# A change to a kernel

A Trainium2 kernel in Tile. Each change is traced through the code before it is run; then its result is given, and at the end why.

## The inputs

From the reference program:

~~~python
D_MODEL = 2048
BATCH = 1
SEQ = 512
DEPTH = 1
N_META = 16
CONV_K = 4
GDN_HEADS = 8
GDN_DK = 128
GDN_DV = 128
GDN_CHUNK = 64
GLA_HEADS = 4
GLA_DK = 128
GLA_DV = 256
GLA_CHUNK = 16
GLA_GATE_RANK = 16
GLA_GATE_NORMALIZER = 16.0
GDN_QK = GDN_HEADS * GDN_DK
GDN_V = GDN_HEADS * GDN_DV
GLA_QK = GLA_HEADS * GLA_DK
GLA_V = GLA_HEADS * GLA_DV
MIX_WIDTH = GDN_V + GLA_V
D_FF = -(-8 * D_MODEL // (3 * 256)) * 256
IN_SPLITS = (2 * GDN_QK + GDN_V, GDN_V, GDN_HEADS, GDN_HEADS, GLA_QK, GLA_QK, GLA_V, GLA_V, GLA_GATE_RANK)
D_IN = sum(IN_SPLITS)
IN_OFFSETS = tuple(int(i) for i in np.cumsum(IN_SPLITS)[:-1])
NORM_EPS = 1e-6
kernel_name = "hybrid_gdn_gla_meta_block"
_first_inputs = setup_inputs
_narrow_inputs = setup_inputs
~~~

The reference program's inputs, by name, type and shape:

~~~text
x: float32 [1, 512, 2048]
meta_tokens: float32 [16, 2048]
attn_norm_w: float32 [1, 2048]
w_in: float32 [1, 2048, 7200]
gdn_conv_w: float32 [1, 4, 3072]
gdn_a_log: float32 [1, 8]
gdn_dt_bias: float32 [1, 8]
gdn_norm_w: float32 [1, 128]
gla_gate_w2: float32 [1, 16, 512]
gla_gate_b: float32 [1, 512]
gla_norm_w: float32 [1, 256]
w_out: float32 [1, 2048, 2048]
ffn_norm_w: float32 [1, 2048]
w_gate: float32 [1, 2048, 5632]
w_up: float32 [1, 2048, 5632]
w_down: float32 [1, 5632, 2048]
final_norm_w: float32 [2048]
~~~

## The kernel

This version passes the check below. Parts that the changes do not touch are left out, as marked.

~~~python
import math
from contextlib import ExitStack
import concourse.bass as bass
import concourse.tile as tile
from concourse import mybir
from concourse.masks import make_identity
from concourse._compat import with_exitstack
F32 = mybir.dt.float32
F32R = mybir.dt.float32r
I32 = mybir.dt.int32
AF = mybir.ActivationFunctionType
ALU = mybir.AluOpType
AX = mybir.AxisListType.X
PSUM = bass.MemoryType.PSUM
DRAM = bass.MemoryType.DRAM
P = 128
D = 2048
KT = D // P
NM = 16
T = 512
NT = T // P
L = NM + T
HL = L // 2
DFF = 5632
EPS = 1e-6
GH, DK = 8, 128
LH = 4
O_Q, O_K, O_V, O_Z, O_A = 0, 1024, 2048, 3072, 4096
O_LQ, O_LK, O_LV, O_LR, O_LO = 4112, 4624, 5136, 6160, 7184
NCH = 5
AR = 21
TB = 11
RAW = 2
WB = 3
DMA_NS = (500, 3500)
SEM_NS = 200
WARM = 9
ORDER = "q0 k0 a0 v0 q1 k1 v1 q2 k2 v2 q3 k3 v3 Q0 V0 V1 Q1 V2 V3 z0 z1 z2 z3 R0 R1 R2 R3"
ZC = 1
EAGER = 1
LATE = 3
SPARE = 2
LIM = 6500
SP_CONV = 2
SP_GLA = 2
SQ = 1
SG = 1
INV = 2
PTB = 8
UB = 3
T4 = 2
N2S = 24
KBLK = (12, 12, 10, 6, 4)
CS = [NM] + [P] * 4
CO = [0] + [NM + P * i for i in range(4)]
class Clock:
    now = 0.0
    last = None
    dma = 0.0
    chain = 0.0
class Paced:
    def __init__(self, eng, clock, fixed, rate):
        self.eng, self.clock, self.fixed, self.rate = eng, clock, fixed, rate
        self.end = 0.0
    def __getattr__(self, name):
        f, ck = getattr(self.eng, name), self.clock
        def issue(*args, **kw):
            out = kw.get("out", args[0] if args else None)
            if name == "dma_start":
                ck.dma = max(ck.dma + DMA_NS[0], ck.chain + DMA_NS[1])
            elif self.rate is None:
                n = math.prod(out.shape[1:])
                cost = n / 2.4 * (1 if kw.get("rhs", out).dtype == F32R else 4) + 4
                ck.now += cost
                ck.chain = max(ck.chain, ck.now) + SEM_NS
# ... lines 76 to 87 left out
):
    nc = tc.nc
    clock = Clock()
    V, A, G, PE, SP = (Paced(*a) for a in (
        (nc.vector, clock, 80, 0.96), (nc.scalar, clock, 170, 1.4), (nc.gpsimd, clock, 200, 0.8),
        (nc.tensor, clock, 0, None), (nc.sync, clock, 0, 1.0)))
    mm = PE.matmul
    LN_EXP = "natural_log_exp_and_others"
    def pool(stack, name, **kw):
        return stack.enter_context(tc.tile_pool(name=name, bufs=kw.pop("bufs", 1), **kw))
    const = pool(ctx, "const")
    wp = pool(ctx, "wp")
    psD = pool(ctx, "psD", bufs=4, space=PSUM)
    psM = pool(ctx, "psM", bufs=4, space=PSUM)
    dram = pool(ctx, "dram", bufs=2, space=DRAM)
    sMx, sAr, sNB, sNA = ExitStack(), ExitStack(), ExitStack(), ExitStack()
    mx = pool(sMx, "mx")
    ar = pool(sAr, "ar", bufs=AR)
    npB = pool(sNB, "npB")
    npA = pool(sNA, "npA", side="right")
    def pd(name):
        return psD.tile([P, 512], F32, name=name, tag="d")
    def pm(name):
        return psM.tile([P, 512], F32, name=name, tag="m")
    live, promised = [0], [0]
    def ta(name, w=L):
        live[0] += 1
        return ar.tile([P, 536], F32, name=name, tag="a")[:, 0:w]
    def tb(name, dt=F32):
        return mx.tile([P, 2, P], dt, name=name, tag="b", bufs=TB)
    def two(ap):
        return ap.rearrange("p (h c) -> p h c", h=2)
    def flat(ap):
        return ap.rearrange("p a b -> p (a b)")
    tasks = []
    def tick():
        for t in list(tasks):
            if max(V.end, A.end) > clock.now + LIM:
                break
            if t[1] <= clock.now:
                step(t)
        clock.chain = clock.now
    def step(t):
        clock.chain = clock.now
        clock.dma = 0.0
        t[1] = math.inf
        try:
            t[1] = (next(t[0]) or 0) + max(clock.chain, clock.dma)
        except StopIteration:
            tasks.remove(t)
    def spawn(gen):
        tasks.append([gen, 0])
    def drain():
        while tasks:
            clock.now += 500
            tick()
    def need(ok):
        stop = clock.now + 1e6
        while not ok():
            assert clock.now < stop
            clock.now += 200
            tick()
    hooks = []
    flags = set()
    def until(f):
        while f not in flags:
            yield
    def free(n):
        live[0] -= n
    def room(n, spare):
        while live[0] + n > AR - spare:
            yield
    def room_now(n):
        promised[0] -= n
        need(lambda: live[0] + n <= AR)
    held = {}
    def acquire(tag, n=1):
        while held.get(tag, 0) >= n:
            yield
        held[tag] = held.get(tag, 0) + 1
    def release(tag):
        held[tag] -= 1
    granules = []
    state = {"dma": 0, "split": 0}
    def grow(i):
        while len(granules) <= i and jobs:
            next_job()
    def fetch(i, eng=A):
        grow(i)
        while state["dma"] <= min(i, len(granules) - 1):
            g = granules[state["dma"]]
            g["raw"] = wp.tile([P, g["kk"], g["cols"]], F32, name="raw", tag="raw", bufs=RAW)
            for ap, c in g["loads"]:
                eng.dma_start(out=g["raw"][:, :, c:c + ap.shape[-1]], in_=ap)
            state["dma"] += 1
    def split(i):
        grow(i)
        while state["split"] <= min(i, len(granules) - 1):
            fetch(state["split"])
            g = granules[state["split"]]
            state["split"] += 1
            raw = g.pop("raw")
            if "split" in g:
                g["w"] = g["split"](raw)
                continue
            last_split()
            h = wp.tile([P, g["kk"], g["cols"]], F32R, name="wh", tag="wh", bufs=WB)
            l = wp.tile([P, g["kk"], g["cols"]], F32R, name="wl", tag="wl", bufs=WB)
            A.copy(out=h, in_=raw)
            V.tensor_tensor(out=l, in0=raw, in1=h.bitcast(F32), op=ALU.subtract)
            g["w"] = (h, l)
    def run_granules(a, b):
        for i in range(a, b):
            g = granules[i]
            split(i + WB - 2)
            fetch(i + WB + RAW - 2)
            for n, u in enumerate(g["units"]):
                u(*g["w"])
                clock.chain = clock.now
                if n == (5 if hooks else 0):
                    split(i + WB - 1)
                if hooks:
                    hooks.pop(0)()
                else:
                    tick()
            split(i + WB - 1)
            g.pop("w", None)
            if g["after"]:
                g["after"]()
    A.preload_act_table_set(LN_EXP)
    ident = const.tile([P, P], F32, name="ident")
    make_identity(nc, ident)
    onesR = const.tile([P, P], F32R, name="onesR")
    ones = onesR.bitcast(F32)
    one_c = const.tile([P, 1], F32, name="one_c")
    V.memset(one_c, 1.0)
    V.tensor_copy(out=onesR, in_=one_c.to_broadcast([P, P]))
    eps_c = const.tile([P, 1], F32, name="eps_c")
    V.memset(eps_c, EPS)
    eps_q = const.tile([P, 1], F32, name="eps_q")
    V.memset(eps_q, EPS * DK)
    colA = const.tile([P, P], F32, name="colA")
    colB = const.tile([P, 8], F32, name="colB")
    rowsA, rowsB = mx.tile([P, P], F32, name="rowsA"), tb("rowsB")
    rowsB = flat(rowsB)[:, 0:P]
    mt = [mx.tile([P, 4, 2, P], F32, name="nt", tag="nt", bufs=2).rearrange("p a b c -> p (a b c)") for _ in range(2)]
    A.dma_start(out=rowsA[96:112], in_=attn_w.rearrange("o (r c) -> (o r) c", c=P))
    A.dma_start(out=rowsA[112:128], in_=ffn_w.rearrange("o (r c) -> (o r) c", c=P))
    A.dma_start(out=rowsA[0:96], in_=conv_w.rearrange("o i (t c) -> (o i t) c", c=P))
    for g in range(2):
        A.dma_start(out=mt[g][0:NM], in_=meta[:, 1024 * g:1024 * g + 1024])
# ... lines 239 to 241 left out
    tri = mx.tile([P, P], F32, name="tri")
    suR = mx.tile([P, P], F32R, name="suR")
    su = suR.bitcast(F32)
    hi64 = mx.tile([P, 1], F32, name="hi64")
    rowm = mx.tile([P, NCH], F32, name="rowm")
    bd32 = mx.tile([P, P], F32, name="bd32")
    lm = {s: mx.tile([P, 64], F32, name=f"lm{s}") for s in (1, 2, 4, 8, 16, 32, 64)}
    alog_b = mx.tile([P, GH], F32, name="alog_b")
    dtb_b = mx.tile([P, GH], F32, name="dtb_b")
    z64 = mx.tile([P, 2, P], F32, name="z64")
    z128 = mx.tile([P, 2, P], F32, name="z128")
    idd = dram.tile([33, 32], F32, name="idd", tag="idd", bufs=1)
    ntms = [mx.tile([32, 2, 32], F32, name=f"ntm{i}") for i in range(2)]
# ... lines 255 to 266 left out
        def blocks(dst, step, w):
            n, m = dst.shape[1:]
            G.affine_select(out=dst, in_=ones[:, 0:n * m].rearrange("p (n m) -> p n m", m=m),
                            pattern=[[-step, n], [0, m]], compare_op=ALU.is_ge, fill=0.0, base=0, channel_multiplier=1)
            G.affine_select(out=dst, in_=dst, pattern=[[step, n], [0, m]], compare_op=ALU.is_ge, fill=0.0,
                            base=w - 1, channel_multiplier=-1)
# ... lines 273 to 278 left out
        SP.dma_start(out=rowsB[0:1], in_=gdn_w)
        SP.dma_start(out=rowsB[1:3], in_=gla_w.rearrange("o (r c) -> (o r) c", c=P))
        SP.dma_start(out=rowsB[3:7], in_=gate_b.rearrange("o (r c) -> (o r) c", c=P))
        SP.dma_start(out=alog_b, in_=a_log[0].partition_broadcast(P))
        SP.dma_start(out=dtb_b, in_=dt_bias[0].partition_broadcast(P))
        SP.dma_start(out=idd[0:32, :], in_=ident[0:32, 0:32])
        SP.dma_start(out=idd[32:33, :], in_=ident[64:65, 0:32])
# ... lines 286 to 288 left out
        V.tensor_copy(out=colB, in_=cps[:, 0:8])
        flags.add("consts")
    def rstd_of(dst, ssq, n):
        A.activation(out=dst, in_=ssq, func=AF.Ln, bias=eps_c[0:ssq.shape[0]], scale=1.0 / n)
        A.activation(out=dst, in_=dst, func=AF.Exp, scale=-0.5)
    def row_bcast(*jobs):
        for _, cols, dg in jobs:
            n, t = cols.shape
            V.tensor_tensor(out=dg[0:n, 0:t * n].rearrange("p (t n) -> p t n", n=n),
                            in0=ident[0:n, None, 0:n].to_broadcast([n, t, n]),
                            in1=cols.unsqueeze(2).to_broadcast([n, t, n]), op=ALU.mult)
        yield
        for dst, cols, dg in jobs:
            n, t = cols.shape
            ps = pm("rb")
            mm(out=ps[:, 0:t * n], lhsT=ones[0:n, :], rhs=dg[0:n, 0:t * n], start=True, stop=True)
            V.tensor_copy(out=dst, in_=ps[:, 0:t * n])
    nA = [npA.tile([P, 8, L], F32R, name=f"nA{i}") for i in range(2)]
    nB = [npB.tile([P, 8, L], F32R, name=f"nB{i}") for i in range(2)]
    def nk(k):
        return [(nA if k < 8 else nB)[i][:, k % 8, :] for i in range(2)]
    R1 = const.tile([P, L], F32, name="R1")
    xv = x.rearrange("b (t p) d -> p (b t) d", p=P)
    ssq = const.tile([P, NT, 4], F32, name="ssq")
    ssm4 = const.tile([NM, 4], F32, name="ssm4")
    ssm = const.tile([NM, 1], F32, name="ssm")
    rs4 = const.tile([P, NT], F32, name="rs4")
    xq = [[ta(f"x{g}_{t}", 512) for t in range(NT)] for g in range(4)]
    def load_x(g):
        for t in range(NT):
            SP.dma_start(out=xq[g][t], in_=xv[:, t, 512 * g:512 * g + 512])
    def n_meta():
        mps = pm("mps")
        for k in range(KT):
            PE.transpose(out=mps[:, NM * k:NM * k + NM], in_=mt[k // 8][0:NM, P * (k % 8):P * (k % 8) + P],
                         identity=ident[0:NM, 0:NM])
        mtmp = flat(tb("mtmp")).rearrange("p (k c) -> p k c", c=NM)
        V.tensor_tensor(out=mtmp, in0=mps[:, 0:256].rearrange("p (k c) -> p k c", c=NM),
                        in1=aw.unsqueeze(2).to_broadcast([P, KT, NM]), op=ALU.mult)
        for i, n in enumerate((nA, nB)):
            A.copy(out=n[0][:, :, 0:NM], in_=mtmp[:, 8 * i:8 * i + 8, :])
            V.tensor_tensor(out=n[1][:, :, 0:NM], in0=mtmp[:, 8 * i:8 * i + 8, :],
                            in1=n[0][:, :, 0:NM].bitcast(F32), op=ALU.subtract)
    n_done = [0]
    def n_tile(k):
        ps = pm("xT")
        for t in range(NT):
            PE.transpose(out=ps[:, P * t:P * t + P], in_=xq[k // 4][t][:, P * (k % 4):P * (k % 4) + P],
                         identity=ident)
        h, l = nk(k)
        A.activation(out=h[:, NM:L], in_=ps, func=AF.Copy, scale=aw[:, k:k + 1])
        V.scalar_tensor_tensor(out=l[:, NM:L], in0=ps, scalar=aw[:, k:k + 1], in1=h[:, NM:L].bitcast(F32),
                               op0=ALU.mult, op1=ALU.subtract)
        n_done[0] = k + 1
    def junk():
        return mx.tile([P, L], F32, name="sg1", tag="sg1", bufs=SG)[:, 0:512]
    def x_sq(g, t):
        A.activation(out=junk(), in_=xq[g][t], func=AF.Square, accum_out=ssq[:, t, g:g + 1])
    def m_sq(g):
        A.activation(out=junk()[0:NM], in_=mt[g // 2][0:NM, 512 * (g % 2):512 * (g % 2) + 512], func=AF.Square,
                     accum_out=ssm4[:, g:g + 1])
    def t_norm():
        V.tensor_reduce(out=rs4, in_=ssq, axis=AX, op=ALU.add)
        V.tensor_reduce(out=ssm, in_=ssm4, axis=AX, op=ALU.add)
        rstd_of(rs4, rs4, D)
        rstd_of(ssm, ssm, D)
        yield
        yield from row_bcast((R1[:, 0:NM], ssm, mx.tile([P, L], F32, name="dg", tag="sg1", bufs=SG)),
                             (R1[:, NM:L], rs4, mx.tile([P, L], F32, name="dg", tag="sq", bufs=SQ)))
        flags.add("R1")
    w_in_v = w_in[0].rearrange("(k p) c -> p k c", p=P)
    def job(loads, evac, full=True, cols=256, mw=P, kk=4, after=None, mid=None, begin=None, hv=None):
        nct = max(1, cols // P)
        hv = hv or ([(0, HL), (HL, L)] if full else [(NM, L)])
# ... lines 363 to 386 left out
    def r1_evac(dst):
        def ev(ct, ps, a, b):
            V.tensor_tensor(out=dst[ct][:, a:b], in0=ps, in1=R1[0:ps.shape[0], a:b], op=ALU.mult)
        return ev
    tokc = mx.tile([P, NCH, 32], F32, name="tokc")
    gT = mx.tile([P, NCH, GH], F32, name="gT")
    gTH = mx.tile([P, NCH, GH], F32R, name="gTH")
    gTL = mx.tile([P, NCH, GH], F32R, name="gTL")
    bT = mx.tile([P, NCH, GH], F32, name="bT")
    t1 = mx.tile([P, NCH, GH], F32, name="t1")
    t2 = mx.tile([P, NCH, GH], F32, name="t2")
    nea = mx.tile([P, GH], F32, name="nea")
    exg = mx.tile([P, 3, NCH, GH], F32, name="exg")
    neg_egc = mx.tile([P, NCH, GH], F32, name="neg_egc")
    abT = mx.tile([64, L], F32, name="abT")
    def ab_job():
        hv = [(0, HL), (HL, L)]
        bank = []
        def split_ab(raw):
            w = wp.tile([P, 8, 64], F32R, name="wab", tag="wh", bufs=WB)
            A.copy(out=w[:, :, 0:32], in_=raw)
            V.tensor_tensor(out=w[:, :, 32:64], in0=raw, in1=w[:, :, 0:32].bitcast(F32), op=ALU.subtract)
            return (w,)
        def unit(k):
            def f(w):
                if k == 0:
                    bank.extend(pd("dn") for _ in hv)
                n_h, n_l = nk(k)
                for rows, mov, first in ((32, n_l, False), (64, n_h, False)) if k else ((64, n_h, True), (32, n_l, False)):
                    for ps, (a, b) in zip(bank, hv):
                        mm(out=ps[0:rows, 0:HL], lhsT=w[:, k % 8, 0:rows], rhs=mov[:, a:b], start=first,
                           stop=(k == KT - 1 and rows == 64))
                if k == KT - 1:
                    for ps, (a, b) in zip(bank, hv):
                        V.tensor_tensor(out=abT[:, a:b], in0=ps[0:64, 0:HL], in1=R1[0:64, a:b], op=ALU.mult)
                    spawn(t_ab())
# ... lines 423 to 430 left out
        ps = pm("abt")
# ... lines 432 to 435 left out
        V.tensor_copy(out=tokc[0:NM, 0, :], in_=halves[0:NM, 0, 0:32])
        V.tensor_copy(out=tokc[:, 1:NCH, :], in_=halves[:, 1:NCH, 0:32])
        V.tensor_tensor(out=tokc[0:NM, 0, :], in0=tokc[0:NM, 0, :], in1=halves[0:NM, 0, 32:64], op=ALU.add)
        V.tensor_tensor(out=tokc[:, 1:NCH, :], in0=tokc[:, 1:NCH, :], in1=halves[:, 1:NCH, 32:64], op=ALU.add)
        bc = lambda ap: ap[:, None, :].to_broadcast([P, NCH, GH])
        V.tensor_tensor(out=t1, in0=tokc[:, :, 16:24], in1=bc(dtb_b), op=ALU.add)
        yield
        A.activation(out=t2, in_=t1, func=AF.Abs)
        A.activation(out=t2, in_=t2, func=AF.Exp, scale=-1.0)
        A.activation(out=t2, in_=t2, func=AF.Ln, bias=one_c)
        A.activation(out=nea, in_=alog_b, func=AF.Exp)
        A.activation(out=bT, in_=tokc[:, :, 24:32], func=AF.Exp, scale=-1.0)
        yield
        V.scalar_tensor_tensor(out=t1, in0=t1, scalar=0.0, in1=t2, op0=ALU.max, op1=ALU.add)
        V.scalar_tensor_tensor(out=t1, in0=t1, scalar=-1.0, in1=bc(nea), op0=ALU.mult, op1=ALU.mult)
        V.tensor_tensor(out=gT, in0=t1, in1=rowm.unsqueeze(2).to_broadcast([P, NCH, GH]), op=ALU.mult)
        V.tensor_scalar(out=bT, in0=bT, scalar1=1.0, scalar2=None, op0=ALU.add)
        V.reciprocal(out=bT, in_=bT)
        V.tensor_copy(out=gTH, in_=gT)
        V.tensor_tensor(out=gTL, in0=gT, in1=gTH.bitcast(F32), op=ALU.subtract)
        yield
        ps = pm("gc")
        for i, m in enumerate((tri, su, ones)):
            mm(out=ps[:, 40 * i:40 * i + 40], lhsT=m, rhs=flat(gT), start=True, stop=True)
        A.activation(out=exg.rearrange("p i c h -> p (i c h)"), in_=ps[:, 0:120], func=AF.Exp)
        V.tensor_scalar(out=neg_egc, in0=exg[:, 0], scalar1=-1.0, scalar2=None, op0=ALU.mult)
        flags.add("ab")
    OM = [None] * 16
    mixd = dram.tile([KT, P, T], F32, name="mixd", tag="mixd", bufs=1)
    def sigmoid(dst, src):
        A.activation(out=dst, in_=src, func=AF.Exp, scale=-1.0)
        A.activation(out=dst, in_=dst, func=AF.Ln, bias=one_c)
        A.activation(out=dst, in_=dst, func=AF.Exp, scale=-1.0)
    def t_silu(t, w):
        yield from acquire("sg1", SG)
        sg = mx.tile([P, L], F32, name="sg1", tag="sg1", bufs=SG)[:, 0:w]
        sigmoid(sg, t)
        yield
        V.tensor_tensor(out=t, in0=t, in1=sg, op=ALU.mult)
        release("sg1")
    def squares(t, w):
        sH = mx.tile([P, L], F32R, name="sqH", tag="sqH", bufs=SQ)[:, 0:w]
        sL = mx.tile([P, L], F32R, name="sqL", tag="sqL", bufs=SQ)[:, 0:w]
        sq = mx.tile([P, L], F32, name="sq", tag="sq", bufs=SQ)[:, 0:w]
        A.activation(out=sq, in_=t, func=AF.Square)
        A.copy(out=sH, in_=sq)
        V.tensor_tensor(out=sL, in0=sq, in1=sH.bitcast(F32), op=ALU.subtract)
        return sq, (sH, sL)
    pres = {}
    def gdn_job(j, gi):
        def begin():
            room_now(2)
            pres[j, gi] = [ta("pre", L + 3) for _ in range(2)]
            for p_ in pres[j, gi]:
                G.memset(p_[:, 0:3], 0.0)
        def ev(ct, ps, a, b):
            V.tensor_tensor(out=pres[j, gi][ct][:, 3 + a:3 + b], in0=ps, in1=R1[:, a:b], op=ALU.mult)
        hv = ((NM - 4, 270), (270, L)) if gi == 0 else None
        job([((O_Q, O_K, O_V)[gi] + 256 * j, 256, 0)], ev, begin=begin, hv=hv,
            after=lambda: flags.add(("pre", j, gi)))
# ... lines 496 to 504 left out
        A.activation(out=acc, in_=pre[:, o:L], func=AF.Copy, scale=colA[:, t:t + 1])
# ... lines 506 to 531 left out
    def blk(ap, odd):
        return ap.rearrange("p h (a b c) -> p h a b c", a=2, b=2)[:, :, :, odd, :]
    def t_pair(j):
# ... lines 535 to 544 left out
        dn = dram.tile([34, 32, 32], F32, name="dn", tag="dn")
        dy = dram.tile([34, 33, 32], F32, name="dy", tag="dy")
        yield from acquire("nt", 2)
        nt = mx.tile([P, 4, 2, P], F32, name="nt", tag="nt", bufs=2)
        ntm = ntms[j % 2]
        PTs = []
        def decays(c):
            n = CS[c]
            g2 = []
            for gx in (gTH, gTL):
                t = tb("g2", F32R)
                G.tensor_tensor(out=t[0:n, :, 0:n], in0=tri[0:n, None, 0:n].to_broadcast([n, 2, n]),
                                in1=gx[0:n, c, hs:hs + 2].bitcast(F32).unsqueeze(2).to_broadcast([n, 2, n]),
                                op=ALU.mult)
                g2.append(t)
            return g2
        g2 = decays(0)
        yield
        for c in range(NCH):
# ... lines 564 to 595 left out
            if c > 0:
                pt = mx.tile([P, 2, P], F32, name="pt", tag="pt", bufs=PTB)
# ... lines 598 to 610 left out
        bl = mx.tile([102, 32, 32], F32, name="bl", tag="bl")
        y = mx.tile([102, 11, 32], F32, name="y", tag="y")
        tmp = mx.tile([102, 128], F32, name="tmp", tag="tmp")
# ... lines 614 to 634 left out
        yc = mx.tile([P, 8, 32], F32, name="yc", tag="yc")
        xc = mx.tile([P, 8, 32], F32, name="xc", tag="xc")
        ym = mx.tile([32, 2, 32], F32, name="ym", tag="ym")
        for b in range(4):
            SP.dma_start(out=yc[32 * b:32 * b + 32], in_=dy[8 * b:8 * b + 8, 0:32].rearrange("x s c -> s x c"))
        SP.dma_start(out=ym, in_=dy[32:34, 0:32].rearrange("x s c -> s x c"))
        yield
        V.transpose(out=flat(xc), in_=flat(yc))
        bdv = bd32.rearrange("p (a b) -> p a b", b=32)
        S = mx.tile([P, 2, P], F32, name="S", tag="S")
        ready = {}
        def prepare(c):
            n, o = CS[c], CO[c]
            if c > 0:
                i = c - 1
                yx = mx.tile([P, 2, 320], F32, name="yx", tag="yx", bufs=2)
# ... lines 651 to 730 left out
        def t_prepare():
            for h in range(2):
                yield from until(("conv", j, 2, h))
            for c in range(NCH):
                if c > 1:
                    yield from until(("scanned", j, c - 2))
                yield from prepare(c)
                yield
                if c == NCH - 1:
                    free(2)
                flags.add(("prepared", j, c))
# ... lines 742 to 757 left out
        ps = None
# ... lines 759 to 775 left out
    def gate_job(base, j, **kw):
        def begin():
            room_now(2)
            zss[base, j] = [ta("zt", T) for _ in range(2)]
        def ev(ct, ps, a, b):
            V.tensor_tensor(out=zss[base, j][ct], in0=ps, in1=R1[:, a:b], op=ALU.mult)
        kw.setdefault("after", lambda: flags.add(("z", base, j)))
        job([((O_Z if base == 0 else O_LR) + 256 * j, 256, 0)], ev, full=False, begin=begin, **kw)
# ... lines 784 to 797 left out
    def gla_qk_job(j):
        def beginq():
            room_now(4)
            lqk[j] = [ta("lq", T) for _ in range(2)], [ta("lk") for _ in range(2)]
        def evq(ct, ps, a, b):
            V.scalar_tensor_tensor(out=lqk[j][0][ct], in0=ps, scalar=float(DK) ** -0.5, in1=R1[:, a:b],
                                   op0=ALU.mult, op1=ALU.mult)
        def evk(ct, ps, a, b):
            V.tensor_tensor(out=lqk[j][1][ct][:, a:b], in0=ps, in1=R1[:, a:b], op=ALU.mult)
        job([(O_LQ + 256 * j, 256, 0)], evq, full=False, begin=beginq)
        job([(O_LK + 256 * j, 256, 0)], evk, after=lambda: flags.add(("lk", j)))
    def gla_v_job(h):
        def begin():
            room_now(2)
            lvs[h] = [ta("lv") for _ in range(2)]
        def ev(ct, ps, a, b):
            V.tensor_tensor(out=lvs[h][ct][:, a:b], in0=ps, in1=R1[:, a:b], op=ALU.mult)
        job([(O_LV + 256 * h, 256, 0)], ev, begin=begin, after=lambda: flags.add(("lv", h)))
    def t_gla(h):
# ... lines 817 to 836 left out
        A.activation(out=e, in_=e, func=AF.Exp, scale=-1.0)
        A.activation(out=e, in_=e, func=AF.Ln, bias=one_c)
        yield
        V.tensor_tensor(out=F, in0=F, in1=e, op=ALU.subtract)
# ... lines 841 to 844 left out
        ps = pm("sc")
# ... lines 846 to 848 left out
        V.tensor_tensor(out=scv, in0=ps.rearrange("p (c x) -> p c x", x=P),
                        in1=ident[:, None, :].to_broadcast([P, 4, P]), op=ALU.mult)
        yield from acquire("nt", 2)
        kst = mx.tile([P, 4, 2, P], F32, name="nt", tag="nt", bufs=2).rearrange("p a b c -> p (a b c)")
# ... lines 853 to 888 left out
        tot = mx.tile([P, 4], F32, name="tot", tag="tot", bufs=2)
        A.activation(out=tot, in_=F[:, NM + P - 1:L:P], func=AF.Exp, scale=1.0 / 16.0)
        A.activation(out=Gx, in_=Gx, func=AF.Exp, scale=1.0 / 16.0)
        A.activation(out=F[:, NM:L], in_=F[:, NM:L], func=AF.Exp, scale=1.0 / 16.0)
        V.tensor_tensor(out=k, in0=k, in1=Gx, op=ALU.mult)
        V.tensor_tensor(out=q, in0=q, in1=F[:, NM:L], op=ALU.mult)
# ... lines 895 to 903 left out
        def by_token(c):
            n, o = CS[c], CO[c]
            pt = pm("lT")
            for i, t in enumerate((k, v[0], v[1])):
                PE.transpose(out=pt[0:n, P * i:P * i + P], in_=t[:, o:o + n], identity=ident)
            kt, vf = flat(tb("lkt")), flat(tb("lvt"))
            A.copy(out=kt[0:n, 0:P], in_=pt[0:n, 0:P])
            A.copy(out=vf[0:n], in_=pt[0:n, P:3 * P])
            tok[c] = kt, vf
        S = flat(tb("lS"))
# ... lines 914 to 941 left out
    sMA, sH, sMB = ExitStack(), ExitStack(), ExitStack()
    mH, mL = [None] * KT, [None] * KT
    def mix_tile(k, pl, stage):
        h, l = (pl.tile([P, T], F32R, name=f"m{q}{k}") for q in "HL")
        SP.dma_start(out=stage, in_=mixd[k])
        def f():
            A.copy(out=h, in_=stage)
            V.tensor_tensor(out=l, in0=stage, in1=h.bitcast(F32), op=ALU.subtract)
            mH[k], mL[k] = h, l
        return f
    def mix_tiles(ks, pl, stage, done):
        pend = []
        ks = list(ks)
        while ks or pend:
            while ks and len(pend) < 3:
                k = ks.pop(0)
                pend.append((mix_tile(k, pl, stage()), clock.now + DMA_NS[1]))
                clock.dma = 0.0
            f, t = pend.pop(0)
            while clock.now < t:
                yield
            f()
            done()
            yield
    def low_done():
        sNA.close()
        mixA = hbox["mixA"] = pool(sMA, "mixA", side="right")
        def stage():
            return ta("mst", T)
        def t_mixA():
            yield from room(3, 0)
            yield from mix_tiles(range(8), mixA, stage, lambda: free(1))
        spawn(t_mixA())
    jobs = ORDER.split()
    tiles = dict(q=2, k=2, v=2, a=0, Q=4, V=2, z=2, R=2)
    def next_job():
# ... lines 978 to 980 left out
        if ready and len(ready) >= (EAGER if len(others) > LATE else 9):
            o = ready[0]
        elif others and (not ready or live[0] + promised[0] + tiles[others[0][0]] <= AR - SPARE):
            o = others[0]
        else:
            o = (ready or gates)[0]
        jobs.remove(o)
        promised[0] += tiles[o[0]]
# ... lines 989 to 999 left out
        if not jobs:
            state["in"] = len(granules)
            granules.extend(rest)
    w_out_v = w_out[0].rearrange("(k p) c -> p k c", p=P)
    hbox = {}
    def tok_major(banks, wv, kbase, ktot, cb, pairs, done, new, used=lambda k: None):
        for g in range(ktot // 2):
            def unit(t, i, g=g):
                def f(wh, wl):
# ... lines 1009 to 1011 left out
                    ts = slice(P * t, P * t + P)
                    need(lambda: pairs(k))
                    hi, lo = pairs(k)
                    for pi, (lhs, mov) in enumerate(((hi, wh), (lo, wh), (hi, wl))):
                        mm(out=banks[t], lhsT=lhs[:, ts], rhs=mov[:, i, :],
                           start=(k == 0 and pi == 0), stop=(k == ktot - 1 and pi == 2))
                    if t == NT - 1:
                        used(k)
                    if k == ktot - 1:
                        done(t, cb, banks[t])
                return f
            granules.append(dict(
                loads=[(wv[:, kbase + 2 * g:kbase + 2 * g + 2, 512 * cb:512 * cb + 512], 0)], kk=2, cols=512,
                units=[unit(t, i) for t in range(NT) for i in range(2)], after=None))
    places = []
    def place():
        pl, tag = places.pop(0)
        return pl.tile([P, T], F32R, name="pl", tag=tag), (pl, tag)
    def t_places(n):
        while len(places) < n:
            yield
    def wo_used(k):
        places.extend([(mix_pool(k), f"m{q}{k}") for q in "HL"])
    ssh = const.tile([P, NT, 4], F32, name="ssh")
    s1c = const.tile([P, NT], F32, name="s1c")
    r2c = const.tile([P, NT], F32, name="r2c")
    R2 = R1[:, 0:T]
    hd = dram.tile([P, NT, D], F32, name="hd", tag="hd", bufs=1)
    def junk2():
        return hbox["st"].tile([P, T], F32, name="jk", tag="jk", bufs=3)
    def wo_done(t, cb, ps):
        need(lambda: ("h", cb) in flags)
        hv = hbox["h"][cb][:, t, :]
        V.tensor_tensor(out=hv, in0=hv, in1=ps, op=ALU.add)
        A.activation(out=junk2(), in_=hv, func=AF.Square, accum_out=ssh[:, t, cb:cb + 1])
    def t_h(cb):
        h = hbox["h"][cb] = hbox["up"].tile([P, NT, T], F32, name="h", tag="h", bufs=2)
        for i in range(0, NT, 2):
            A.dma_start(out=h[:, i:i + 2, :], in_=xv[:, i:i + 2, T * cb:T * cb + T])
            yield
        flags.add(("h", cb))
    B = [None] * (KT // 2)
    def t_scale():
        s = s1c
        rstd_of(s, ssh[:, :, 0], T)
        dg = hbox["dg"] = hbox["up"].tile([P, NT, P], F32, name="dgs", tag="dgs")
        V.tensor_tensor(out=dg, in0=ident[:, None, :].to_broadcast([P, NT, P]),
                        in1=s.unsqueeze(2).to_broadcast([P, NT, P]), op=ALU.mult)
        yield
    def t_n2(cb):
        h = hbox["h"][cb]
        yield from acquire("n2")
        yield
        if cb == 0:
            yield from t_scale()
        for j in (2 * cb, 2 * cb + 1):
            bt = hbox["up"].tile([P, 4, 256], F32, name="bt", tag="t4", bufs=T4)
            for i in range(2):
                k = 2 * j + i
                ps = pm("hT")
                c = 128 * (k % 4)
                for t in range(NT):
                    mm(out=ps[:, P * t:P * t + P], lhsT=h[:, t, c:c + P], rhs=hbox["dg"][:, t, :], start=True, stop=True)
                A.activation(out=bt[:, 2 * i:2 * i + 2, :], in_=ps, func=AF.Copy, scale=fw[:, k:k + 1])
            b12, b11, b22, b21 = (bt[:, i, :] for i in range(4))
            yield
            rt = hbox["up"].tile([P, 4, 256], F32, name="rt", tag="t4", bufs=T4)
            q, r1, r2, r3 = (rt[:, i, :] for i in range(4))
            V.tensor_tensor(out=r1, in0=b11, in1=b12, op=ALU.subtract)
            V.tensor_tensor(out=r2, in0=b22, in1=r1, op=ALU.subtract)
            V.tensor_tensor(out=q, in0=b21, in1=r2, op=ALU.subtract)
            V.scalar_tensor_tensor(out=r3, in0=b22, scalar=-1.0, in1=b12, op0=ALU.mult, op1=ALU.subtract)
            yield from t_places(7)
            pl = [place() for _ in range(7)]
            todo = list(zip(pl, (b11, b21, b22, q, r1, r2, r3)))
            for part in (todo[:3], todo[3:]):
                for (p_, _), src in part:
                    A.copy(out=p_[:, 0:256], in_=src)
                for (p_, _), src in part:
                    V.tensor_tensor(out=p_[:, 256:512], in0=src, in1=p_[:, 0:256].bitcast(F32), op=ALU.subtract)
                yield
            B[j] = pl
        SP.dma_start(out=hd[:, :, T * cb:T * cb + T], in_=h)
        release("n2")
        if cb < 2:
            yield from t_h(cb + 2)
        if cb == 3:
            V.tensor_reduce(out=r2c, in_=ssh, axis=AX, op=ALU.add)
            rstd_of(r2c, r2c, D)
# ... lines 1101 to 1105 left out
    for cb in range(4):
        tok_major({}, w_out_v, 0, KT, cb, lambda k: mH[k] and (mH[k], mL[k]), wo_done, lambda: pd("wo"),
                  wo_used if cb == 3 else lambda k: None)
    n_wo = len(granules)
    w_gate_v = w_gate[0].rearrange("(k p) c -> p k c", p=P)
    w_up_v = w_up[0].rearrange("(k p) c -> p k c", p=P)
    w_dn_v = w_down[0].rearrange("(k p) c -> p k c", p=P)
    KD = DFF // P
    NU = DFF // 128
    actd = dram.tile([KD, P, T], F32, name="actd", tag="actd", bufs=1)
    late = []
    def between():
        if late:
            late.pop(0)()
    def last_split():
        f = hbox.pop("split", None)
        if f:
            f()
    def split_up(raw):
        r = raw.rearrange("p (j q) (m c) -> p j (q m) c", q=2, m=2)
        a21, a11, a22, a12 = (r[:, :, i, :] for i in range(4))
        up = hbox["up"]
        ah = up.tile([P, 2, 3, P], F32R, name="ah", tag="ah", bufs=UB)
        al = up.tile([P, 2, 3, P], F32R, name="al", tag="al", bufs=UB)
        sh = wp.tile([P, 2, 4, P], F32R, name="sh", tag="wh", bufs=WB)
        sl = wp.tile([P, 2, 4, P], F32R, name="sl", tag="wl", bufs=WB)
        s = up.tile([P, 2, 4, P], F32, name="us", tag="us", bufs=2)
        A.copy(out=ah, in_=r[:, :, 1:4, :])
        V.tensor_tensor(out=s[:, :, 0:2, :], in0=r[:, :, 1:3, :], in1=r[:, :, 0:1, :].to_broadcast([P, 2, 2, P]),
                        op=ALU.subtract)
        between()
        V.tensor_tensor(out=al, in0=r[:, :, 1:4, :], in1=ah.bitcast(F32), op=ALU.subtract)
        V.tensor_tensor(out=s[:, :, 2, :], in0=s[:, :, 1, :], in1=a11, op=ALU.add)
        between()
        last_split()
        V.tensor_tensor(out=s[:, :, 3, :], in0=a12, in1=s[:, :, 2, :], op=ALU.subtract)
        between()
        A.copy(out=sh, in_=s)
        hbox["split"] = lambda: V.tensor_tensor(out=sl, in0=s, in1=sh.bitcast(F32), op=ALU.subtract)
        return [[(ah[:, j, i, :], al[:, j, i, :]) for i in range(3)]
                + [(sh[:, j, i, :], sl[:, j, i, :]) for i in range(4)] for j in range(2)],
    PRODUCTS = (((5, 5), (2, 1)), ((3, 6), (4, 4)), ((1, 3), (6, 2)), ((0, 0),))
    sgs = {}
    def up_block(n):
        banks = []
        wv, c0 = (w_gate_v, w_up_v)[n % 2], 256 * (n // 2)
        def evac():
            def two_(ps):
                return ps.rearrange("p (a b) -> p a b", a=2)
            if n % 2 == 0:
                need(lambda: "R2" in flags)
                sgs[0] = hbox["up"].tile([P, 2, 4, 256], F32, name="cu", tag="h", bufs=2)
            cu = sgs[0][:, n % 2]
            p1 = hbox["up"].tile([P, 1, 256], F32, name="p1", tag="p1")
            ba, bb, bc, bd = banks
            A.copy(out=p1[:, 0, :], in_=bd[:, 0:256])
            yield
            V.tensor_tensor(out=cu[:, 0:4:3, :], in0=p1.to_broadcast([P, 2, 256]), in1=two_(ba), op=ALU.add)
            yield
            V.tensor_tensor(out=cu[:, 1:3, :], in0=cu[:, 0:1, :].to_broadcast([P, 2, 256]), in1=two_(bb), op=ALU.add)
            yield
            V.tensor_tensor(out=cu[:, 0, :], in0=cu[:, 1, :], in1=bb[:, 256:512], op=ALU.add)
            V.tensor_tensor(out=cu[:, 1:3, :], in0=cu[:, 1:3, :], in1=two_(bc), op=ALU.add)
            yield
            cu = cu.rearrange("p (m h) c -> p m (h c)", m=2)
            if n % 2 == 0:
                V.tensor_tensor(out=cu, in0=cu, in1=R2.unsqueeze(1).to_broadcast([P, 2, T]), op=ALU.mult)
                A.activation(out=cu, in_=cu, func=AF.Silu)
                if n == NU - 2:
                    A.preload_act_table_set(LN_EXP)
            else:
                V.tensor_tensor(out=cu, in0=cu, in1=sgs[0][:, 0].rearrange("p (m h) c -> p m (h c)", m=2), op=ALU.mult)
                SP.dma_start(out=actd[n - 1:n + 1].rearrange("k p t -> p k t"), in_=cu)
            yield
        def at_end():
            steps = evac()
            late.extend([lambda: next(steps)] * 5)
        for g in range(4):
            def unit(i, b, g=g):
                def f(w):
                    j = 2 * g + i
                    if j == 0:
                        if n == 1 and b == 0:
                            need(lambda: "R2" in flags)
                        banks.append((pd if n % 2 == 0 else pm)("ub"))
                    need(lambda: B[j])
                    for half, (wi, bi) in enumerate(PRODUCTS[b]):
                        (wh, wl), x_ = w[i][wi], B[j][bi][0]
                        out = banks[b][:, 256 * half:256 * half + 256]
                        for pi, (lhs, mov) in enumerate(((wh, x_[:, 0:256]), (wh, x_[:, 256:512]), (wl, x_[:, 0:256]))):
                            mm(out=out, lhsT=lhs, rhs=mov, start=(j == 0 and half == 0 and pi == 0),
                               stop=(j == KT // 2 - 1 and half == len(PRODUCTS[b]) - 1 and pi == 2))
                    if n == NU - 1 and b == 3:
                        places.extend(p_ for _, p_ in B[j])
                return f
            granules.append(dict(
                loads=[(wv[:, 4 * g:4 * g + 4, c0:c0 + 256], 0)], kk=4, cols=256, split=split_up,
                units=[unit(i, b) for i in range(2) for b in range(4)],
                after=at_end if g == 3 else None))
    for n in range(NU):
        up_block(n)
    n_up = len(granules)
    ssf = const.tile([P, NT, 4], F32, name="ssf")
    rf = const.tile([P, NT], F32, name="rf")
    ov = out.rearrange("b (t p) d -> p (b t) d", p=P)
    acts = {}
    lw = {}
    def dn_done(t, cb, ps):
        need(lambda: "h" in flags)
        hv = hbox["hf"][:, t, 512 * cb:512 * cb + 512]
        V.scalar_tensor_tensor(out=hv, in0=ps, scalar=r2c[:, t:t + 1], in1=hv, op0=ALU.mult, op1=ALU.add)
    def dn_last(t, cb, ps):
        h, fwb = hbox["hf"], hbox["fwb"]
        dn_done(t, cb, ps)
        hv = h[:, t, 512 * cb:512 * cb + 512]
        A.activation(out=junk2(), in_=hv, func=AF.Square, accum_out=ssf[:, t, cb:cb + 1])
        r = rf[:, t:t + 1]
        if cb == 3:
            V.tensor_reduce(out=r, in_=ssf[:, t, :], axis=AX, op=ALU.add)
            rstd_of(r, r, D)
        V.tensor_tensor(out=hv, in0=hv, in1=fwb[:, 512 * cb:512 * cb + 512], op=ALU.mult)
        if cb == 3:
            for c, eng in ((0, V), (1, A), (2, V), (3, A)):
                hv = h[:, t, 512 * c:512 * c + 512]
                if eng is V:
                    V.tensor_scalar(out=hv, in0=hv, scalar1=r, scalar2=None, op0=ALU.mult)
                else:
                    A.activation(out=hv, in_=hv, func=AF.Copy, scale=r)
                SP.dma_start(out=ov[:, t, 512 * c:512 * c + 512], in_=hv)
    def t_stream(what):
        pend = []
        what = list(what)
        while what or pend:
            while what and len(pend) < 3:
                src, dst, key = what.pop(0)
                raw = junk2()
                A.dma_start(out=raw, in_=src)
                pend.append((raw, dst, key, clock.now + DMA_NS[1]))
                clock.dma = 0.0
            raw, dst, key, t = pend.pop(0)
            while clock.now < t:
                yield
            yield from t_places(2)
            (h, ph), (l, pl) = place(), place()
            A.copy(out=h, in_=raw)
            V.tensor_tensor(out=l, in0=raw, in1=h.bitcast(F32), op=ALU.subtract)
            dst[key] = h, l, ph, pl
            yield
    kb = [sum(KBLK[:i]) for i in range(len(KBLK) + 1)]
    LK = kb[-2]
    for k0, k1 in zip(kb[:-2], kb[1:-1]):
        def used(k, k0=k0):
            places.extend(acts[k0 + k][2:])
        for cb in range(4):
            tok_major({}, w_dn_v, k0, k1 - k0, cb, lambda k, k0=k0: (k0 + k in acts) and acts[k0 + k][0:2], dn_done,
                      lambda: pd("dwn"), used if cb == 3 else lambda k: None)
    def run_last():
        for t in range(NT):
            ts = slice(P * t, P * t + P)
            for cb in range(4):
                ps = pm("dwn")
                for k in range(LK, KD):
                    wh, wl = lw[k, cb][0:2]
                    hi, lo = acts[k][0:2]
                    for pi, (lhs, mov) in enumerate(((hi, wh), (lo, wh), (hi, wl))):
                        mm(out=ps, lhsT=lhs[:, ts], rhs=mov, start=(k == LK and pi == 0),
                           stop=(k == KD - 1 and pi == 2))
                dn_last(t, cb, ps)
    rest = granules[:]
    granules.clear()
    with tc.manual_schedule():
        load_x(0)
        fetch(0, SP)
        load_x(1)
        fetch(1, SP)
        load_x(2)
        load_x(3)
        warm = pm("warm")
        ones_w = mx.tile([P, L], F32R, name="ones_w", tag="sqH", bufs=SQ)[:, 0:512]
        V.tensor_copy(out=ones_w, in_=one_c.to_broadcast([P, 512]))
        for _ in range(WARM):
            mm(out=warm, lhsT=onesR, rhs=ones_w, start=True, stop=True)
        clock.now = clock.chain = 0.0
        cps = pm("cps")
        PE.transpose(out=cps[:, 0:P], in_=rowsA, identity=ident)
        V.tensor_copy(out=colA, in_=cps[:, 0:P])
        for k in range(2):
            n_tile(k)
        split(0)
        n_meta()
        for k in range(2, 4):
            n_tile(k)
        squares_left = [lambda g=g, t=t: x_sq(g, t) for g in range(4) for t in range(NT)]
        squares_left[8:8] = [lambda g=g: m_sq(g) for g in range(4)]
        for k in range(4, KT):
            hooks.append(lambda k=k: n_tile(k))
            hooks.append(lambda n=2 if k < 12 else 1: [squares_left.pop(0)() for _ in range(n) if squares_left])
        def start():
            while squares_left:
                squares_left.pop(0)()
            free(16)
            for t in [t_norm(), t_consts()] + [t_pair(j) for j in range(4)]:
                spawn(t)
            tick()
# ... lines 1310 to 1312 left out
        i = 0
        while jobs or i < state["in"]:
            run_granules(i, i + 1)
            i += 1
# ... lines 1317 to 1319 left out
        sNB.close()
        sAr.close()
        sMx.close()
        n2p = pool(sH, "n2p")
        hbox["st"] = pool(sH, "st")
        mixB = pool(sH, "mixB")
        sU = ExitStack()
        hbox["up"] = pool(sU, "up")
        hbox["h"] = {}
        places.extend((n2p, f"n{i}") for i in range(N2S))
        def t_mixB():
            yield from mix_tiles(range(8, KT), mixB, junk2, lambda: None)
            yield from t_h(0)
            yield 5000
            yield from t_h(1)
        mix_pool = lambda k: hbox["mixA"] if k < 8 else mixB
        spawn(t_mixB())
        for cb in range(4):
            run_granules(n_in + max(1, 8 * cb), n_in + 8 * cb + 8)
            spawn(t_n2(cb))
        run_granules(n_in + n_wo, n_in + n_up - 4)
        spawn(t_stream([(actd[k], acts, k) for k in range(LK)]
                       + [(actd[k], acts, k) for k in range(LK, KD)]
# ... lines 1343 to 1346 left out
        sU.close()
        dp = pool(sH, "dp")
        h = hbox["hf"] = dp.tile([P, NT, D], F32, name="hf")
        fwb = hbox["fwb"] = dp.tile([P, D], F32, name="fwb")
        def t_hf():
            for cb in range(4):
                A.dma_start(out=h[:, :, 512 * cb:512 * cb + 512], in_=hd[:, :, 512 * cb:512 * cb + 512])
                yield
            flags.add("h")
            A.dma_start(out=fwb, in_=final_w.partition_broadcast(P))
        spawn(t_hf())
        run_granules(n_in + n_up, len(granules))
        drain()
        run_last()
        sH.close()
        sMA.close()
_INS = ['x', 'meta_tokens', 'attn_norm_w', 'w_in', 'gdn_conv_w', 'gdn_a_log', 'gdn_dt_bias', 'gdn_norm_w',
        'gla_gate_w2', 'gla_gate_b', 'gla_norm_w', 'w_out', 'ffn_norm_w', 'w_gate', 'w_up', 'w_down',
        'final_norm_w']
_OUTS = [((1, T, D), 'float32')]
def kernel(**inputs):
# ... lines 1368 to 1374 left out
    for name in _INS:
        a = _np.ascontiguousarray(inputs[name])
        arrays[f"in_{name}_dram"] = a
        args.append(nc.dram_tensor(f"in_{name}_dram", a.shape, _mybir.dt.from_np(a.dtype), kind="ExternalInput").ap())
    for i, (shape, dtype) in enumerate(_OUTS):
        dt = _mybir.dt.from_np(_np.dtype(dtype))
        args.append(nc.dram_tensor(f"out_{i}_dram", shape, dt, kind="ExternalOutput").ap())
# ... lines 1382 to 1387 left out
~~~

## The check

Each version is built for the chip and then run in the instruction-level simulator with its race detector on. The run must end, and the outputs must be finite and agree with the reference within bounds. A version can fail by a data race, a semaphore race, a deadlock, NaN or inf, wrong values, a read of memory that it has not written, or a refusal by the build. The simulator fills memory that was never written with NaN and refuses most reads of bytes that still belong to an earlier tile. Tile gives a tile its slot at its first write; tiles of one tag take their slots in the order in which the code first writes them, while other ready work may be reordered; a deadlock over slots is found when the kernel is built. The race detector takes semaphore waits and drains, with what follows from them, as order. Queue order serves between TensorE's matmuls and transposes, except in the row-tile case below; on another engine it does not order a compute instruction's write after an earlier compute instruction's read, whatever the distance. It also counts as data races, when nothing orders them, two engines on one PSUM bank and 32-partition quadrant, reads included; two matmuls from different row tiles of one tiling mode into one bank and quadrant; and two Pool instructions in which different Q7 cores both read or both write the same 16 partitions, the cores being counted from each operand's start partition. A wait on an engine's compute instruction covers its earlier compute instructions. Most reads of SBUF or PSUM bytes last written under another tensor's name are refused, padding included.

## Change 1, to the kernel above

~~~diff
--- before.py
+++ after.py
@@ -1134,14 +1134,16 @@
         V.tensor_tensor(out=s[:, :, 0:2, :], in0=r[:, :, 1:3, :], in1=r[:, :, 0:1, :].to_broadcast([P, 2, 2, P]),
                         op=ALU.subtract)
         between()
-        V.tensor_tensor(out=al, in0=r[:, :, 1:4, :], in1=ah.bitcast(F32), op=ALU.subtract)
+        last_split()
+        between()
         V.tensor_tensor(out=s[:, :, 2, :], in0=s[:, :, 1, :], in1=a11, op=ALU.add)
         between()
-        last_split()
         V.tensor_tensor(out=s[:, :, 3, :], in0=a12, in1=s[:, :, 2, :], op=ALU.subtract)
-        between()
         A.copy(out=sh, in_=s)
-        hbox["split"] = lambda: V.tensor_tensor(out=sl, in0=s, in1=sh.bitcast(F32), op=ALU.subtract)
+        def low():
+            V.tensor_tensor(out=al, in0=r[:, :, 1:4, :], in1=ah.bitcast(F32), op=ALU.subtract)
+            V.tensor_tensor(out=sl, in0=s, in1=sh.bitcast(F32), op=ALU.subtract)
+        hbox["split"] = low
         return [[(ah[:, j, i, :], al[:, j, i, :]) for i in range(3)]
                 + [(sh[:, j, i, :], sl[:, j, i, :]) for i in range(4)] for j in range(2)],
     PRODUCTS = (((5, 5), (2, 1)), ((3, 6), (4, 4)), ((1, 3), (6, 2)), ((0, 0),))
~~~

### Trace

1. Hunks, in order.
 - The `al` subtraction (reads `r`, a view of `raw`, and `ah`) leaves its place. `last_split()` and a `between()` take it.
 - The later `last_split()` and the `between()` after `s[:, :, 3, :]` go.
 - `hbox["split"]` now holds `low()`: `al` from `r` and `ah`, then `sl` from `s` and `sh`. Tags touched: `raw` (RAW=2), `ah`/`al` (UB=3), `us` (2), `wh`/`wl` (WB=3). No PSUM bank, shape or index changes.

2. Are the `between()` calls still three? Before: after `s[0:2]`, after `s[2]`, after `s[3]`. After: after `s[0:2]`, after `last_split()`, after `s[2]`. Three in each, so the five `late` steps still fit in two splits.

3. Are the new operands legal? They are the same VectorE subtractions over SBUF with the same shapes and dtypes, and the `al` one comes later. `low` is a local function bound to this call's `al, r, ah, sl, s, sh`, so no later call rebinds them.

4. Is `al` written before its matmuls? Call the current granule i. `run_granules` does `split(i + WB - 2)` = split(i+1), `fetch(i + WB + RAW - 2)` = fetch(i+3), unit 0, then `split(i + WB - 1)` = split(i+2). Once steady, split(i+1) was done in trip i-1. `low(i+1)` is emitted inside split_up(i+2), in trip i after unit 0. Units of i+1 run in trip i+1, so `al(i+1)` precedes them, as `sl` already did. At the end of the up granules, `split` of a down granule calls `last_split()` before making `h`.

5. Do `ah`/`al` slots suffice? split_up(i+2) writes `ah(i+2)` in the slot of `ah(i-1)`, last read by trip i-1. `al(i+2)` is written in trip i+1, in the slot of `al(i-1)`. Three slots suffice. For `us`, `s(i+2)` takes the slot of `s(i)`, whose last reader `low(i)` was emitted in trip i-1. These close.

6. Does `raw` still have its last reader before its slot is retaken? Real numbers, counting from u = first up granule.
 - Trip u-2: `fetch(u+1)`; after unit 0, `split(u)` emits `A.copy(out=ah...)`, the `s` steps and `A.copy(out=sh...)`. `low(u)` is pending and reads raw(u).
 - Trip u-1 opens: `split(u)` is a no-op, and `fetch(u+2)` makes `raw(u+2)` and issues `eng.dma_start` into it. Live raws are u and u+1, filling both slots. The only slot to take is raw(u)'s.
 - Then come unit 0 and split(u+1), and only there `last_split()` emits `low(u)`, the last reader of raw(u).

 The DMA into raw(u+2) thus stands in the program ahead of the read on which raw(u)'s release depends. Before the change, the last reader of raw(u) was the `al` subtraction inside split(u), one trip earlier; the deferred lambda touched only `s`, `sh` and `sl`.

7. Does anything printed flush `low` between split(u) and fetch(u+2)? `last_split` is called in `split` and `split_up` only, among printed lines. `fetch` and the up units do not call it. The lines left out of `tok_major`'s `unit` are unseen. For a middle up trip, i = u+20, `unit` in `up_block` is printed whole: fetch(u+23) precedes `low(u+21)`, with no flush between. The last up trips repeat it, with a down granule's raw as the new tile.

8. Could the engines untangle it at run time? The DMA sits on the ScalarE queue. `low(u)` on VectorE needs `ah(u)` and `sh(u)`, both ScalarE copies issued earlier, and the preceding `s(u+1)` needs raw(u+1), already fetched. For `raw(u+2)` the engine queues alone therefore form no cycle. The slot is given when the build reaches the new tile's first write, however, and this block is under `tc.manual_schedule()`, where emission order is hand-made. If that order were kept between the engines too, raw(u+2) would want a slot whose release lies behind it: a deadlock over slots. It is avoided if the VectorE read runs ahead of the waiting DMA. The printed code guards other reuse in program order (`acquire`, `room`, `free`), which fits an order that is kept.

9. Could it be a race or a stale read instead? The release depends on all accessors, `low` included, so the DMA cannot be let onto bytes still to be read. If the slot were granted after hoisting, the values would be correct. Neither race nor wrong values follows.

10. Weighing: slots, order and counts close for `al`, `ah`, `us` and the `between()` steps. One fault stands: with RAW=2, each up granule's raw slot is wanted at the opening of a trip, while its last reader is emitted after unit 0 of that trip. The forecast is a slot deadlock found at build, first at raw(u+2). The doubt is whether the scheduler may advance the ready VectorE read.

Verdict before the run: it deadlocks (chance of passing: 17 in 100).

### Result

The version deadlocked.

~~~text
DeadlockException: Deadlock detected!
Tile raw_10856 (needed by I-10857, InstDMACopy from kernel.py::81) is waiting for a slot of tag 'raw' (without tag= or offset=, a tile's tag is its name) of pool 'wp' (bufs=2); all of that tag's slots are held by raw_10726, raw_10800.
If the tiles on a line above must be live at the same time, raise bufs= for their tag or give some of them another tag.
  line 1384, in kernel: with _tile.TileContext(nc) as tc:
~~~

## Trying a fix

`raw_10856`, wanted by DMA `I-10857`, waits for a slot of `raw`; `raw_10726` and `raw_10800` fill RAW=2, the older likely awaiting its own `low`. A repair must emit pending `low` before `fetch` takes a slot; doing so inside `fetch` covers every caller without another buffer.

~~~diff
--- before.py
+++ after.py
@@ -176,4 +176,5 @@
         grow(i)
         while state["dma"] <= min(i, len(granules) - 1):
+            last_split()
             g = granules[state["dma"]]
             g["raw"] = wp.tile([P, g["kk"], g["cols"]], F32, name="raw", tag="raw", bufs=RAW)
~~~

At the opening of trip u-1, `low(u)` now precedes the DMA into raw(u+2), so raw(u) has its last reader. Its inputs `ah(u)` and `sh(u)` were issued in trip u-2. The `al` and `sl` slots come from granule u-3, whose units have ended, and no space is added. The `between()` calls stay three. The remaining risk is an interaction with left-out lines near the last up granules, which looks small. Chance of passing: 90 in 100.

The patched version passed the check.

The run confirms that flushing `low` inside `fetch` closes the slot deadlock; the patched version was not run on a chip. It cures the fault, with `al` still deferred past `split_up`. The `sl` half also moves ahead of the DMA, more than `raw` needs, and in steady trips `last_split()` in `split_up` finds nothing. The "must" in the try is too strict: `bufs=RAW + 1` on `raw` is another possible repair, its space untested. The sentence that takes the `al` slot from granule u-3 fits only from the fourth up granule on; for the first three up granules `al` takes a slot of its tag that no tile has held yet.

## Why change 1 failed

The rule, which fits the message and the code, is that under this hand-made order, with every slot of the tag held, a slot request cannot be met if the last read of the tile whose slot it needs waits, directly or through other engines, for work written behind the request on its engine. Before the change every read of `raw` in `split_up`, the one of `a12` included, was emitted inside that granule's own split, one trip before the `fetch` that wanted the slot; the deferred lambda touched only `s`, `sh` and `sl`.

On a chip. The build stops while the instructions are being ordered, so no program exists and nothing reaches a chip.

The trace in hindsight. Step 6 found the deferred read behind the `fetch`, with steps 7 and 8 ruling out an earlier flush and naming the slot wait. One detail in step 6 is false: "the last reader of raw(u) was the `al` subtraction inside split(u)". The last reader there was `V.tensor_tensor(out=s[:, :, 3, :], in0=a12, ...)`, since `a12` is also a view of `raw`. It too lies inside split(u), so "one trip earlier" holds. Step 7's "The last up trips repeat it" rests partly on left-out lines, because the printed call ends at `n_in + n_up - 4`. Step 8 left open whether the ready VectorE read could be moved ahead of the waiting DMA. The failing run shows that for `raw_10856` the read did not come ahead of the DMA, and the patched version passed once the read was written first. No second fault showed.

To carry over. When a read of a rotating tile is deferred under `tc.manual_schedule()`, into a callback or otherwise, list in emission order the read and the next first write that wants that tile's slot; where the read can wait, on its engine or through others, for work written behind that write, write the read first or give the tag enough further slots to cover the tiles that the deferral keeps held.
